# Retention stage: regrouping the LRU projection products, their weight sums and the first GDN weight sums over the token tiles

A Trainium2 kernel in raw Bass, reviewed for correctness before it was run.

## The reference

~~~python
import math
import jax, jax.numpy as jnp
from jax import lax
import numpy as np
D_MODEL = 1024
BATCH = 1
SEQ = 1024
DEPTH = 1
PLE_DIM = 256
BRANCH_WIDTH = D_MODEL // 2
HEAD_DIM = 128
RET_HEADS = BRANCH_WIDTH // HEAD_DIM
GDN_HEADS = BRANCH_WIDTH // HEAD_DIM
LRU_WIDTH = BRANCH_WIDTH
LRU_BLOCKS = 8
LRU_C = 8.0
CONV_WIDTH = 4
CHUNK = 64
N_BRANCHES = 3
ROPE_BASE = 10000.0
N_EXPERTS = 64
TOP_K = 8
N_GROUPS = 8
TOPK_GROUPS = 4
EXPERT_FF = 256
SHARED_FF = 256
ROUTED_SCALE = 2.5
MOE_BLOCK = 256
LN_EPS = 1e-5
DN_ALPHA = (2 * DEPTH) ** 0.25
DN_BETA = (8 * DEPTH) ** -0.25
IN_SPLITS = (BRANCH_WIDTH, BRANCH_WIDTH, BRANCH_WIDTH, BRANCH_WIDTH,
             3 * BRANCH_WIDTH, BRANCH_WIDTH, GDN_HEADS, GDN_HEADS,
             LRU_WIDTH, LRU_WIDTH,
             N_BRANCHES * D_MODEL)
D_IN = sum(IN_SPLITS)
kernel_name = 'hybrid_ret_gdn_rglru_moe_deepnorm'
def layer_norm(x, g, b):
    xf = x.astype(jnp.float32)
    mu = xf.mean(-1, keepdims=True)
    var = jnp.square(xf - mu).mean(-1, keepdims=True)
    return ((xf - mu) * lax.rsqrt(var + LN_EPS) * g + b).astype(x.dtype)
def causal_dwconv(x, w):
    c = x.shape[-1]
    return lax.conv_general_dilated(x, w[:, None, :].astype(x.dtype), window_strides=(1,),
                                    padding=[(w.shape[0] - 1, 0)],
                                    dimension_numbers=('NWC', 'WIO', 'NWC'), feature_group_count=c)
def to_chunks(t):
    b, s, h, d = t.shape
    return t.reshape(b, s // CHUNK, CHUNK, h, d).transpose(0, 3, 1, 2, 4)
def from_chunks(t):
    b, h, n, c, d = t.shape
    return t.transpose(0, 2, 3, 1, 4).reshape(b, n * c, h, d)
def rotary(x):
    s, d = x.shape[1], x.shape[-1]
    inv_freq = ROPE_BASE ** (-jnp.linspace(0.0, 1.0, d // 2, dtype=jnp.float32))
    ang = jnp.arange(s, dtype=jnp.float32)[:, None] * inv_freq[None, :]
    cos = jnp.cos(ang)[None, :, None, :]
    sin = jnp.sin(ang)[None, :, None, :]
    x1, x2 = x[..., : d // 2], x[..., d // 2:]
    return jnp.concatenate([x1 * cos - x2 * sin, x2 * cos + x1 * sin], axis=-1)
def l2norm(x):
    return x * lax.rsqrt(jnp.sum(x * x, axis=-1, keepdims=True) + 1e-6)
def retention(q, k, v):
    b, s, h, dk = q.shape
    log_gamma = jnp.log1p(-jnp.exp2(-5.0 - jnp.arange(h, dtype=jnp.float32)))
    q = rotary(q)
    k = rotary(k) * (dk ** -0.5)
    qc, kc, vc = to_chunks(q), to_chunks(k), to_chunks(v)
    pos = jnp.arange(CHUNK, dtype=jnp.float32)
    diff = pos[:, None] - pos[None, :]
    causal = diff >= 0
    intra_decay = jnp.where(causal, jnp.exp(log_gamma[:, None, None] * jnp.where(causal, diff, 0.0)), 0.0)
    scores = jnp.einsum('bhncd,bhnmd->bhncm', qc, kc) * intra_decay[None, :, None]
    o_intra = jnp.einsum('bhncm,bhnmv->bhncv', scores, vc)
    q_decay = jnp.exp(log_gamma[:, None] * (pos + 1.0))[None, :, :, None]
    k_decay = jnp.exp(log_gamma[:, None] * (CHUNK - 1.0 - pos))[None, :, :, None]
    chunk_decay = jnp.exp(log_gamma * CHUNK)[None, :, None, None]
    def step(state, xs):
        q_n, k_n, v_n = xs
        o_n = jnp.einsum('bhcd,bhdv->bhcv', q_n * q_decay, state)
        state = state * chunk_decay + jnp.einsum('bhcd,bhcv->bhdv', k_n * k_decay, v_n)
        return state, o_n
    state0 = jnp.zeros((b, h, dk, v.shape[-1]), jnp.float32)
    _, o_inter = lax.scan(step, state0, (jnp.moveaxis(qc, 2, 0), jnp.moveaxis(kc, 2, 0), jnp.moveaxis(vc, 2, 0)))
    return from_chunks(o_intra + jnp.moveaxis(o_inter, 0, 2))
def gated_delta_rule(q, k, v, beta, log_alpha):
    b, s, h, dk = q.shape
    q = q * (dk ** -0.5)
    qc, kc, vc = to_chunks(q), to_chunks(k), to_chunks(v)
    bc = to_chunks(beta[..., None])[..., 0]
    gc = jnp.cumsum(to_chunks(log_alpha[..., None])[..., 0], axis=-1)
    lower = jnp.tril(jnp.ones((CHUNK, CHUNK), bool))
    strict = jnp.tril(jnp.ones((CHUNK, CHUNK), bool), -1)
    gdiff = gc[..., :, None] - gc[..., None, :]
    decay = jnp.where(lower, jnp.exp(jnp.where(lower, gdiff, 0.0)), 0.0)
    kb = kc * bc[..., None]
    a_strict = jnp.where(strict, jnp.einsum('bhncd,bhnmd->bhncm', kb, kc) * decay, 0.0)
    t_mat = a_strict + jnp.eye(CHUNK, dtype=jnp.float32)
    u = lax.linalg.triangular_solve(t_mat, vc * bc[..., None], left_side=True, lower=True, unit_diagonal=True)
    w = lax.linalg.triangular_solve(t_mat, kb * jnp.exp(gc)[..., None], left_side=True, lower=True, unit_diagonal=True)
    qk = jnp.einsum('bhncd,bhnmd->bhncm', qc, kc) * decay
    q_dec = qc * jnp.exp(gc)[..., None]
    k_dec = kc * jnp.exp(gc[..., -1:] - gc)[..., None]
    g_last = jnp.exp(gc[..., -1])[..., None, None]
    def step(state, xs):
        u_n, w_n, qk_n, qd_n, kd_n, gl_n = xs
        v_new = u_n - jnp.einsum('bhcd,bhdv->bhcv', w_n, state)
        o_n = jnp.einsum('bhcd,bhdv->bhcv', qd_n, state) + jnp.einsum('bhcm,bhmv->bhcv', qk_n, v_new)
        state = state * gl_n + jnp.einsum('bhcd,bhcv->bhdv', kd_n, v_new)
        return state, o_n
    xs = (jnp.moveaxis(u, 2, 0), jnp.moveaxis(w, 2, 0), jnp.moveaxis(qk, 2, 0),
          jnp.moveaxis(q_dec, 2, 0), jnp.moveaxis(k_dec, 2, 0), jnp.moveaxis(g_last, 2, 0))
    state0 = jnp.zeros((b, h, dk, v.shape[-1]), jnp.float32)
    _, o = lax.scan(step, state0, xs)
    return from_chunks(jnp.moveaxis(o, 0, 2))
def rg_lru(x, w_r, b_r, w_i, b_i, lam):
    b, s, wdt = x.shape
    xb = x.reshape(b, s, LRU_BLOCKS, wdt // LRU_BLOCKS)
    r = jax.nn.sigmoid(jnp.einsum('bsgi,gij->bsgj', xb, w_r.astype(jnp.float32)).reshape(b, s, wdt) + b_r)
    i = jax.nn.sigmoid(jnp.einsum('bsgi,gij->bsgj', xb, w_i.astype(jnp.float32)).reshape(b, s, wdt) + b_i)
    log_a = -LRU_C * r * jax.nn.softplus(-lam.astype(jnp.float32))
    a = jnp.exp(log_a)
    gated_in = jnp.sqrt(-jnp.expm1(2.0 * log_a)) * (i * x)
    def combine(left, right):
        a1, h1 = left
        a2, h2 = right
        return a1 * a2, a2 * h1 + h2
    _, h = lax.associative_scan(combine, (a, gated_in), axis=1)
    return h
def hybrid_mixer(h, w_in, b_in, ret_norm_g, ret_norm_b, gdn_conv_w, gdn_a_log, gdn_dt_bias, gdn_norm_g,
                 lru_conv_w, lru_conv_b, lru_w_r, lru_b_r, lru_w_i, lru_b_i, lru_lambda, w_branch, w_out):
    b, s, d = h.shape
    f32 = jnp.float32
    split_at = [int(c) for c in np.cumsum(IN_SPLITS)[:-1]]
    (rq, rk, rv, rg, gqkv, gg, gb, ga, lx, lg, mg) = jnp.split(h @ w_in + b_in, split_at, axis=-1)
    o_ret = retention(rq.astype(f32).reshape(b, s, RET_HEADS, HEAD_DIM),
                      rk.astype(f32).reshape(b, s, RET_HEADS, HEAD_DIM),
                      rv.astype(f32).reshape(b, s, RET_HEADS, HEAD_DIM))
    mu = o_ret.mean(-1, keepdims=True)
    var = jnp.square(o_ret - mu).mean(-1, keepdims=True)
    o_ret = ((o_ret - mu) * lax.rsqrt(var + LN_EPS)).reshape(b, s, BRANCH_WIDTH) * ret_norm_g + ret_norm_b
    y_ret = jax.nn.silu(rg.astype(f32)) * o_ret
    qkv = jax.nn.silu(causal_dwconv(gqkv, gdn_conv_w)).astype(f32)
    gq, gk, gv = jnp.split(qkv, 3, axis=-1)
    q = l2norm(gq.reshape(b, s, GDN_HEADS, HEAD_DIM))
    k = l2norm(gk.reshape(b, s, GDN_HEADS, HEAD_DIM))
    v = gv.reshape(b, s, GDN_HEADS, HEAD_DIM)
    beta = jax.nn.sigmoid(gb.astype(f32))
    log_alpha = -jnp.exp(gdn_a_log.astype(f32)) * jax.nn.softplus(ga.astype(f32) + gdn_dt_bias)
    o_gdn = gated_delta_rule(q, k, v, beta, log_alpha)
    o_gdn = o_gdn * lax.rsqrt(jnp.mean(o_gdn * o_gdn, axis=-1, keepdims=True) + 1e-6) * gdn_norm_g
    y_gdn = (o_gdn * jax.nn.silu(gg.astype(f32).reshape(b, s, GDN_HEADS, HEAD_DIM))).reshape(b, s, BRANCH_WIDTH)
    xc = (causal_dwconv(lx, lru_conv_w) + lru_conv_b).astype(f32)
    y_lru = jax.nn.gelu(lg.astype(f32)) * rg_lru(xc, lru_w_r, lru_b_r, lru_w_i, lru_b_i, lru_lambda)
    branches = jnp.stack([y_ret, y_gdn, y_lru], axis=2).astype(h.dtype)
    branches = jnp.einsum('bsnw,nwd->bsnd', branches, w_branch)
    gates = jax.nn.sigmoid(mg.reshape(b, s, N_BRANCHES, d))
    return jnp.sum(gates * branches, axis=2) @ w_out
def swiglu(x, w_gu, w_down):
    gate, up = jnp.split(x @ w_gu, 2, axis=-1)
    return (jax.nn.silu(gate) * up) @ w_down
def routed_experts(xt, eidx, gw, w_gu, w_down):
    n, d = xt.shape
    e = w_gu.shape[0]
    k = eidx.shape[1]
    a = n * k
    flat_e = eidx.reshape(-1)
    flat_t = jnp.repeat(jnp.arange(n, dtype=jnp.int32), k)
    flat_w = gw.reshape(-1).astype(xt.dtype)
    order = jnp.argsort(flat_e)
    se = flat_e[order]
    counts = jnp.zeros((e,), jnp.int32).at[flat_e].add(1)
    starts = jnp.cumsum(counts) - counts
    padded = (counts + MOE_BLOCK - 1) // MOE_BLOCK * MOE_BLOCK
    pends = jnp.cumsum(padded)
    pstarts = pends - padded
    dest = pstarts[se] + jnp.arange(a, dtype=jnp.int32) - starts[se]
    n_blocks = -(-a // MOE_BLOCK) + e
    rows = n_blocks * MOE_BLOCK
    row_tok = jnp.full((rows,), n, jnp.int32).at[dest].set(flat_t[order])
    row_w = jnp.zeros((rows,), xt.dtype).at[dest].set(flat_w[order])
    blk_start = jnp.arange(n_blocks, dtype=jnp.int32) * MOE_BLOCK
    blk_e = jnp.minimum(jnp.searchsorted(pends, blk_start, side='right'), e - 1).astype(jnp.int32)
    x_pad = jnp.concatenate([xt, jnp.zeros((1, d), xt.dtype)], axis=0)
    def block(acc, inp):
        tok, wt, ex = inp
        y = swiglu(x_pad[tok], w_gu[ex], w_down[ex])
        return acc.at[tok].add((y * wt[:, None]).astype(acc.dtype)), None
    out, _ = lax.scan(block, jnp.zeros((n + 1, d), xt.dtype),
                      (row_tok.reshape(n_blocks, MOE_BLOCK), row_w.reshape(n_blocks, MOE_BLOCK), blk_e))
    return out[:n]
def moe(x, router_w, router_b, exp_w_gu, exp_w_down, sh_w_gu, sh_w_down):
    b, s, d = x.shape
    xt = x.reshape(b * s, d)
    n = xt.shape[0]
    scores = jax.nn.sigmoid((xt @ router_w).astype(jnp.float32))
    sel = scores + router_b.astype(jnp.float32)
    grp_score = lax.top_k(sel.reshape(n, N_GROUPS, N_EXPERTS // N_GROUPS), 2)[0].sum(-1)
    _, gidx = lax.top_k(grp_score, TOPK_GROUPS)
    gmask = jax.nn.one_hot(gidx, N_GROUPS, dtype=jnp.float32).sum(1) > 0
    emask = jnp.repeat(gmask, N_EXPERTS // N_GROUPS, axis=1)
    _, eidx = lax.top_k(jnp.where(emask, sel, -jnp.inf), TOP_K)
    gw = jnp.take_along_axis(scores, eidx, axis=1)
    gw = gw / jnp.sum(gw, axis=-1, keepdims=True) * ROUTED_SCALE
    routed = routed_experts(xt, eidx, gw, exp_w_gu, exp_w_down)
    shared = swiglu(xt, sh_w_gu, sh_w_down)
    return (routed + shared).reshape(b, s, d)
def setup_inputs(seed: int = 0) -> dict:
    key = jax.random.key(seed)
    ks = iter(jax.random.split(key, 40))
    L, D, W, H = DEPTH, D_MODEL, BRANCH_WIDTH, GDN_HEADS
    nrm = lambda shape, scale: jax.random.normal(next(ks), shape, jnp.float32) * scale
    gain = lambda shape: 1.0 + nrm(shape, 0.02)
    dt = jnp.exp(jax.random.uniform(next(ks), (L, H), jnp.float32, math.log(0.001), math.log(0.1)))
    a0 = jax.random.uniform(next(ks), (L, LRU_WIDTH), jnp.float32, 0.9, 0.999)
    a_base = a0 ** (1.0 / LRU_C)
    return {
        'x': nrm((BATCH, SEQ, D), 1.0),
        'p': nrm((DEPTH, BATCH, SEQ, PLE_DIM), 1.0),
        'ln_in_g': gain((D,)),
        'ln_in_b': nrm((D,), 0.02),
        'w_in': nrm((L, D, D_IN), D ** -0.5),
        'b_in': nrm((L, D_IN), 0.02),
        'ret_norm_g': gain((L, W)),
        'ret_norm_b': nrm((L, W), 0.02),
        'gdn_conv_w': nrm((L, CONV_WIDTH, 3 * W), CONV_WIDTH ** -0.5),
        'gdn_a_log': jnp.log(jax.random.uniform(next(ks), (L, H), jnp.float32, 1.0, 16.0)),
        'gdn_dt_bias': dt + jnp.log(-jnp.expm1(-dt)),
        'gdn_norm_g': gain((L, HEAD_DIM)),
        'lru_conv_w': nrm((L, CONV_WIDTH, LRU_WIDTH), CONV_WIDTH ** -0.5),
        'lru_conv_b': nrm((L, LRU_WIDTH), 0.02),
        'lru_w_r': nrm((L, LRU_BLOCKS, LRU_WIDTH // LRU_BLOCKS, LRU_WIDTH // LRU_BLOCKS), (LRU_WIDTH // LRU_BLOCKS) ** -0.5),
        'lru_b_r': nrm((L, LRU_WIDTH), 0.02),
        'lru_w_i': nrm((L, LRU_BLOCKS, LRU_WIDTH // LRU_BLOCKS, LRU_WIDTH // LRU_BLOCKS), (LRU_WIDTH // LRU_BLOCKS) ** -0.5),
        'lru_b_i': nrm((L, LRU_WIDTH), 0.02),
        'lru_lambda': jnp.log(a_base) - jnp.log1p(-a_base),
        'w_branch': nrm((L, N_BRANCHES, W, D), W ** -0.5),
        'w_out': nrm((L, D, D), D ** -0.5 * DN_BETA),
        'ln1_g': gain((L, D)),
        'ln1_b': nrm((L, D), 0.02),
        'router_w': nrm((L, D, N_EXPERTS), D ** -0.5),
        'router_b': nrm((L, N_EXPERTS), 0.01),
        'exp_w_gu': nrm((L, N_EXPERTS, D, 2 * EXPERT_FF), D ** -0.5),
        'exp_w_down': nrm((L, N_EXPERTS, EXPERT_FF, D), EXPERT_FF ** -0.5 * DN_BETA),
        'sh_w_gu': nrm((L, D, 2 * SHARED_FF), D ** -0.5),
        'sh_w_down': nrm((L, SHARED_FF, D), SHARED_FF ** -0.5 * DN_BETA),
        'ple_w_e': nrm((L, PLE_DIM, D), PLE_DIM ** -0.5 * DN_BETA),
        'ple_w_g': nrm((L, D, D), D ** -0.5),
        'ple_b_g': nrm((L, D), 0.02),
        'ln2_g': gain((L, D)),
        'ln2_b': nrm((L, D), 0.02),
    }
def reference(x, p, ln_in_g, ln_in_b, w_in, b_in, ret_norm_g, ret_norm_b, gdn_conv_w, gdn_a_log, gdn_dt_bias,
              gdn_norm_g, lru_conv_w, lru_conv_b, lru_w_r, lru_b_r, lru_w_i, lru_b_i, lru_lambda, w_branch, w_out,
              ln1_g, ln1_b, router_w, router_b, exp_w_gu, exp_w_down, sh_w_gu, sh_w_down, ple_w_e, ple_w_g,
              ple_b_g, ln2_g, ln2_b):
    h = layer_norm(x, ln_in_g, ln_in_b)
    for l in range(DEPTH):
        mix = hybrid_mixer(h, w_in[l], b_in[l], ret_norm_g[l], ret_norm_b[l], gdn_conv_w[l], gdn_a_log[l],
                           gdn_dt_bias[l], gdn_norm_g[l], lru_conv_w[l], lru_conv_b[l], lru_w_r[l], lru_b_r[l],
                           lru_w_i[l], lru_b_i[l], lru_lambda[l], w_branch[l], w_out[l])
        h = layer_norm(DN_ALPHA * h + mix, ln1_g[l], ln1_b[l])
        ffn = moe(h, router_w[l], router_b[l], exp_w_gu[l], exp_w_down[l], sh_w_gu[l], sh_w_down[l])
        ple = jax.nn.sigmoid(h @ ple_w_g[l] + ple_b_g[l]) * (p[l].astype(h.dtype) @ ple_w_e[l])
        h = layer_norm(DN_ALPHA * h + ffn + ple, ln2_g[l], ln2_b[l])
    return h
_drawn_inputs = setup_inputs
def setup_inputs(seed=0):
    import zlib
    import numpy as np
    out = dict(_drawn_inputs(seed))
    spreads = {}
    factors = {'ret_norm_g': 3.495,
     'ret_norm_b': 3.008,
     'gdn_norm_g': 3.996,
     'lru_b_r': 28.074,
     'lru_b_i': 27.242,
     'ple_b_g': 30.666,
     'ln2_g': 7.539,
     'ln2_b': 7.802}
    for name, (base, spread) in spreads.items():
        noise = np.random.default_rng([zlib.crc32(name.encode()), seed]).standard_normal(out[name].shape)
        drawn = base * np.exp(spread * noise) if base else spread * noise
        out[name] = __import__('jax').numpy.asarray(drawn.astype(out[name].dtype))
    for name, factor in factors.items():
        out[name] = (out[name] * factor).astype(out[name].dtype)
    return out
~~~

## The kernel before

This version passed the check below.

Parts that the change does not touch are left out, as marked.

~~~python
import math
from contextlib import ExitStack
import numpy as np
import concourse.bass as bass
from concourse import mybir
F32 = mybir.dt.float32
I32 = mybir.dt.int32
ALU = mybir.AluOpType
ACT = mybir.ActivationFunctionType
AX = mybir.AxisListType
P = 128
SEQ = 1024
D = 1024
NT = SEQ // P
KD = D // P
W = 512
H = 4
CH = W // P
HALF = 512
HP = P // 2
NE = 64
FF = 256
OVB = NE
NBLK = 2 * NE + OVB
RING = 5
PADR = 2 * P
QD = D // 4
QC = QD // 32
SLOTS_AT = 5
TOPK = 8
NG = 8
GS = NE // NG
PLE = 256
LEVELS = 7
LN_EPS = 1e-5
ALPHA = 2.0 ** 0.25
LRU_C = 8.0
ROUTED_SCALE = 2.5
C_RQ, C_RK, C_RV, C_RG = 0, W, 2 * W, 3 * W
C_QKV = 4 * W
C_GG = C_QKV + 3 * W
C_BA = C_GG + W
C_LX = C_BA + 2 * H
C_LG = C_LX + W
C_MG = C_LG + W
COLS = {}
# ... lines 47 to 54 left out
N_COLS = _col_plan()
CONSTS = {}
# ... lines 57 to 68 left out
PLACES = place_order()
# ... lines 70 to 79 left out
N_CONSTS = _const_plan()
GAMMA = [1.0 - 2.0 ** (-5 - h) for h in range(H)]
# ... lines 82 to 127 left out
ARENA = 53000
def build(nc, a, out):
    ctx = ExitStack()
    with ctx:
        stage_sems = []
        def sem(name):
            stage_sems.append(nc.alloc_semaphore(name=name))
            return stage_sems[-1]
        A = ctx.enter_context(nc.sbuf_tensor("arena", [P, ARENA], F32))
        PS = ctx.enter_context(nc.psum_tensor("banks", [P, 8, 512], F32))
        h_d = nc.dram_tensor("h_scratch", (P, NT, D), F32).ap()
        gb_d = nc.dram_tensor("row_scratch", (2 * NT * H, P), F32).ap()
        hx_d = nc.dram_tensor("hx_scratch", (SEQ + PADR, D), F32).ap()
        hp_d = nc.dram_tensor("hp_scratch", (SEQ + PADR, D), F32).ap()
        gt_d = nc.dram_tensor("gt_scratch", (SEQ + PADR, NE), F32).ap()
        acc_d = nc.dram_tensor("acc_scratch", (SEQ + PADR, D), F32).ap()
        slot_d = nc.dram_tensor("slot_scratch", (NBLK * P, 1), F32).ap()
        y_d = {n: nc.dram_tensor(f"y_{n}_scratch", (P, CH, SEQ), F32).ap() for n in ("ret", "lru")}
# ... lines 146 to 168 left out
        r_w = [nc.alloc_semaphore(name=f"r_w{i}") for i in range(2)]
        r_par = nc.alloc_semaphore(name="r_par")
        g_w = [nc.alloc_semaphore(name=f"g_w{i}") for i in range(3)]
        o_w = [nc.alloc_semaphore(name=f"o_w{i}") for i in range(2)]
        h_saved = nc.alloc_semaphore(name="h_saved")
        ret_saved = nc.alloc_semaphore(name="ret_saved")
        pads_in = nc.alloc_semaphore(name="pads_in")
        R_RING = base + 3 * NT * W + CH * SEQ
        PADS = SEQ + 4
        G_RING = base + 3 * CH * PADS + 2 * NT * W
        G_Y = G_RING + 2 * KD * W
        L_RAW = ARENA - CH * PADS - CH * SEQ
        L_YL = ARENA - CH * SEQ
        O_W = ARENA - KD * D
        r_ring = [carve(KD * W, R_RING + i * KD * W).rearrange("p (k n) -> p k n", k=KD) for i in range(2)]
        bias3 = carve(3 * W, R_RING + 2 * KD * W)
        QUNITS = 6
        q_slot = [carve(KD * 2 * P, R_RING + i * KD * 2 * P).rearrange("p (k n) -> p k n", k=KD) for i in range(2)]
        QT_SUMS = [carve(4 * HALF, G_RING + i * 4 * HALF).rearrange("p (k s) -> p k s", k=4) for i in range(4)]
        QW_SUMS = [[carve(4 * P, at + i * 4 * P).rearrange("p (k n) -> p k n", k=4) for i in range(4)]
# ... lines 189 to 193 left out
        R_GROUPS = (C_RQ, C_RK, C_RV, C_RG, C_LX, C_LG)
# ... lines 195 to 238 left out
        RT = [carve(4 * HALF, L_RAW + i * 4 * HALF).rearrange("p (k s) -> p k s", k=4) for i in (2, 0, 1, 3)]
        LS = [carve(W, at).rearrange("p (k n) -> p k n", k=4) for at in (top[0], R_RING + 2 * KD * W + 2 * W)]
        assert top[0] + W <= L_RAW
        RS = {1: [carve(2 * W, temps_end - 8 * W + i * 2 * W).rearrange("p (k n) -> p k n", k=4) for i in range(4)],
              2: [yr.rearrange("p c s -> p (c s)")[:, i * 2 * W:(i + 1) * 2 * W].rearrange("p (k n) -> p k n", k=4) for i in range(4)]}
        RGS = [[carve(W, temps_end - 8 * W + (4 * u + i) * W).rearrange("p (k n) -> p k n", k=4) for i in range(4)] for u in range(2)]
# ... lines 245 to 278 left out
        RG_AT = 2 * 4 * 7
        RG_CB = 2 * 4 * 9
        L_AT, L_CB, L_WS = RG_AT + 2 * 7, RG_CB + 2 * 8, 16
        Q_AT, Q_CB, Q_WS, Q_TS = L_AT + 4 * 7, L_CB + 4 * 8, L_WS + 4 * 4, 4
        Q_ALL = Q_AT + 7 * QUNITS
# ... lines 284 to 329 left out
        def ret_tensor(pe):
# ... lines 331 to 347 left out
            pe.wait_ge(r_w[0], 16)
            for j in range(8):
                if j + 1 < NT:
                    turn_tile(j + 1)
                pe.wait_ge(a_hT, 2 * j + 2)
                freed(j - 2)
                project_tokens(pe, r_ring[0], j % 2, j).then_inc(r_job, 1)
            def product(n, lhs, rhs, width):
                if n >= 4:
                    pe.wait_ge(r_cb, combined(n - 4))
                for k in range(4):
                    last = nc.tensor.matmul(PS[:, 4 + n % 4, 0:width], lhs(k), rhs(k), start=(k == 0), stop=(k == 3))
                last.then_inc(r_p, 1)
            def seven(n, tok, tsum, wq, wsum, s0, put):
                put(n, tok(0, 0), wq(0, 0))
                pe.wait_ge(r_s, s0 + 2)
                pe.wait_ge(r_t, 2)
                put(n + 1, tsum(1), wsum(1))
                put(n + 2, tok(1, 0), wq(0, 1))
                pe.wait_ge(r_s, s0 + 3)
                pe.wait_ge(r_t, 3)
                put(n + 3, tsum(2), wsum(2))
                put(n + 4, tsum(0), wsum(0))
                pe.wait_ge(r_t, 4)
                put(n + 5, tsum(3), wq(1, 1))
                pe.wait_ge(r_s, s0 + 4)
                put(n + 6, tok(1, 1), wsum(3))
            for g in (1, 2):
                pe.wait_ge(r_w[g % 2], 16 * (g // 2 + 1))
                for i in range(4):
                    rows = slice(i * P, (i + 1) * P)
                    seven(28 * (g - 1) + 7 * i, lambda j, half: tok_quarter(j, half)[:, :, rows], lambda x: RT[x][:, :, rows],
                          lambda c, j: in_quarter(r_ring[g % 2], c, j, 0, W // 2), lambda x: RS[g][x], 4 * (g - 1),
                          lambda n, x, y: product(n, lambda k: x[:, k, :], lambda k: y[:, k, :], W // 2))
            pe.wait_ge(r_w[1], 32)
            for u in range(2):
                seven(RG_AT + 7 * u, tok_quarter, lambda x: RT[x],
                      lambda c, j: in_quarter(r_ring[1], c, j, 2 * u * P, P), lambda x: RGS[u][x], 8 + 4 * u,
                      lambda n, x, y: product(n, lambda k: y[:, k, :], lambda k: x[:, k, :], HALF))
            def lru_steps(first, end):
                for step in range(first, end):
                    n, k = divmod(step, 4)
                    u, idx = divmod(n, 7)
                    if k == 0:
                        if idx == 0 and u % 2 == 0:
                            pe.wait_ge(r_w[u // 2], 48)
                        if n < 2:
                            pe.wait_ge(r_evD, 7 + n)
                        else:
                            pe.wait_ge(r_cb, combined(L_AT + n - 2))
                        if idx in (1, 3, 6):
                            pe.wait_ge(r_s, L_WS + 4 * u + {1: 2, 3: 3, 6: 4}[idx])
                    w = (l_quarter(u, 0, 0), LS[1], l_quarter(u, 0, 1), l_quarter(u, 1, 0), LS[0], l_quarter(u, 1, 1), l_quarter(u, 0, 1))[idx]
                    tok = (tok_quarter(0, 0), RT[1], tok_quarter(1, 0), RT[2], RT[0], RT[3], tok_quarter(1, 1))[idx]
                    last = nc.tensor.matmul(PS[:, n % 2, :], w[:, k, :], tok[:, k, :], start=(k == 0), stop=(k == 3))
                    if k == 3:
                        last.then_inc(r_p, 1)
            def turned_out(t):
                pe.wait_ge(r_on, t + 1)
                if t:
                    pe.wait_ge(r_yt, t)
                for hh in range(H):
                    hs = slice(hh * P, (hh + 1) * P)
                    last = nc.tensor.transpose(PS[:, 7, hs], on_r[:, hs], ident)
                last.then_inc(r_to, 1)
            def tile_in(t):
                pe.wait_ge(r_rot, t + 1)
                if t:
                    pe.wait_ge(r_qT, t)
                    pe.wait_ge(r_kT, t)
                for hh in range(H):
                    last = nc.tensor.transpose(PS[:, 2, hh * P:(hh + 1) * P], qr[:, hh * P:(hh + 1) * P], ident)
                last.then_inc(r_tq, 1)
                for hh in range(H):
                    last = nc.tensor.transpose(PS[:, 3, hh * P:(hh + 1) * P], kr[:, hh * P:(hh + 1) * P], ident)
                last.then_inc(r_tk, 1)
                if t == NT - 1:
                    return
                if t:
                    pe.wait_ge(r_S, t)
                else:
                    pe.wait_ge(r_cb, RG_CB + 16)
                for hh in range(H):
                    hs = slice(hh * P, (hh + 1) * P)
                    last = nc.tensor.matmul(PS[:, 6, hs], kd_r[:, hs], v3[:, t, hs], start=True, stop=True)
                last.then_inc(r_dS, 1)
            tile_in(0)
            for t in range(NT):
                lru_steps(14 * t, 14 * t + 4)
                pe.wait_ge(r_qT, t + 1)
                pe.wait_ge(r_kT, t + 1)
                if t:
                    pe.wait_ge(r_sT, t)
                for hh in range(H):
                    hs = slice(hh * P, (hh + 1) * P)
                    last = nc.tensor.matmul(PS[:, 4, hs], kTs[:, hs], qTs[:, hs], start=True, stop=True)
                last.then_inc(r_sc, 1)
                if t:
                    turned_out(t - 1)
                lru_steps(14 * t + 4, 14 * t + 8)
                pe.wait_ge(r_sT, t + 1)
                if t:
                    pe.wait_ge(r_qTd, t + 1)
                    pe.wait_ge(r_S, t)
                    pe.wait_ge(r_on, t)
                for hh in range(H):
                    hs = slice(hh * P, (hh + 1) * P)
                    last = nc.tensor.matmul(PS[:, 5, hs], sT[:, hs], v3[:, t, hs], start=True, stop=(t == 0))
                    if t:
                        last = nc.tensor.matmul(PS[:, 5, hs], qTd[:, hs], S_r[t % 2][:, hs], start=False, stop=True)
                last.then_inc(r_o, 1)
                lru_steps(14 * t + 8, 14 * t + 12)
                if t + 1 < NT:
                    tile_in(t + 1)
                lru_steps(14 * t + 12, 14 * t + 14)
            turned_out(NT - 1)
        def ret_scalar(act):
            act.dma_start(ident, a["consts"][:, 0:P]).then_inc(a_id, 16)
            for i, name in enumerate(("ln_in_g", "ln_in_b")):
                act.dma_start(gb16[i * KD:(i + 1) * KD, :], a[name].rearrange("(k p) -> k p", p=P)).then_inc(a_gb16, 16)
            act.wait_ge(a_gbt, 1)
            nc.scalar.activation(gb_col, PS[:, 0, 0:2 * KD], ACT.Copy).then_inc(a_gbt, 1)
            act.wait_ge(a_gbt, 2)
            for i in range(2 * NT):
                t, j = i // 2, i % 2
                act.wait_ge(a_tp, i + 1)
                for c in range(4):
                    k = 4 * j + c
                    last = nc.scalar.activation(hT[:, k, t * P:(t + 1) * P], PS[:, 4 + i % 4, c * P:(c + 1) * P], ACT.Identity,
                                                bias=gb_col[:, KD + k:KD + k + 1], scale=gb_col[:, k:k + 1])
                last.then_inc(a_hT, 1)
                if i == 1:
                    act.dma_start(g_row_in, row("ln_in_g", 0, D)).then_inc(a_gb, 16)
                    act.dma_start(b_row_in, row("ln_in_b", 0, D)).then_inc(a_gb, 16)
                if i == 5:
                    act.dma_start(cst[:, P:N_CONSTS], a["consts"][:, P:N_CONSTS]).then_inc(a_par, 16)
                    act.dma_start(cols, a["cols"]).then_inc(a_par, 16)
            act.wait_ge(a_par, 32)
            act.wait_ge(pads_in, 144)
            def lru_moved(u, c, half):
                ch, need = 2 * u + c, 3
                if u == 1 and c == 1 and half:
                    need = 4
                elif u >= 2:
                    need = 4 if (u, c, half) in ((2, 0, 0), (2, 0, 1), (2, 1, 0)) else 5
                act.wait_ge(r_p, L_AT + 21 + need + 1)
                act.wait_ge(r_cb, L_CB + 8 * min(u, 2) + 8)
                if u == 3:
                    act.wait_ge(r_cb, L_CB + 24 + {(0, 0): 3, (0, 1): 8, (1, 0): 7, (1, 1): 5}[c, half])
                if u < 2:
                    nc.scalar.activation(raw_l[:, ch, 3 + half * HALF:3 + (half + 1) * HALF], l_out(u, c, half),
                                         ACT.Identity, bias=col("b_lx", ch)).then_inc(r_evA, 1)
                else:
                    nc.scalar.activation(yl[:, ch - CH, half * HALF:(half + 1) * HALF], l_out(u, c, half),
                                         ACT.Gelu_apprx_tanh, bias=col("b_lg", ch - CH)).then_inc(r_evA, 1)
            for u in range(2):
                for c, half, done in ((0, 0, 3), (1, 1, 5), (1, 0, 7), (0, 1, 8)):
                    act.wait_ge(r_cb, RG_CB + 8 * u + done)
                    ysl = yr[:, 2 * u + c, half * HALF:(half + 1) * HALF]
                    nc.scalar.activation(ysl, ysl, ACT.Silu, bias=col("b_rg", 2 * u + c)).then_inc(r_evA, 1)
            def turned(t):
                act.wait_ge(r_tq, t + 1)
                if t:
                    act.wait_ge(r_sc, t)
                    act.wait_ge(r_qTd, t)
                nc.scalar.activation(qTs, PS[:, 2, :], ACT.Copy).then_inc(r_qT, 1)
                act.wait_ge(r_tk, t + 1)
                nc.scalar.activation(kTs, PS[:, 3, :], ACT.Copy).then_inc(r_kT, 1)
            def tile_out(t):
                act.wait_ge(r_to, t + 1)
                if t:
                    act.wait_ge(r_y, t)
                for hh in range(H):
                    hs = slice(hh * P, (hh + 1) * P)
                    last = nc.scalar.activation(yt[:, hs], PS[:, 7, hs], ACT.Identity,
                                                bias=col("ret_b", hh), scale=col("ret_g", hh))
                last.then_inc(r_yt, 1)
            turned(0)
            for t in range(NT):
                if t:
                    tile_out(t - 1)
                if t + 1 < NT:
                    turned(t + 1)
            for u in range(2):
                for c in range(2):
                    for half in range(2):
                        lru_moved(u, c, half)
            for c in range(2):
                for half in range(2):
                    lru_moved(2, c, half)
            tile_out(NT - 1)
            for c, half in ((1, 1), (0, 0), (1, 0), (0, 1)):
                lru_moved(3, c, half)
        def q_weight_sums(v, u, which):
            def wq(c, j):
                return in_quarter(q_slot[u % 2], c, j, 0, P)
            W1, W2, W3, W4 = QW_SUMS[u]
            v.wait_ge(g_w[u % 2], 16 * (u // 2 + 1))
            for x in which:
                if x == 1:
                    nc.vector.tensor_tensor(W1, wq(1, 0), wq(1, 1), ALU.add).then_inc(r_s, 1)
                elif x == 2:
                    v.wait_ge(r_s, Q_WS + 4 * u + 1)
# ... lines 551 to 556 left out
        def ret_vector(v):
# ... lines 558 to 654 left out
                link(nc.vector.tensor_tensor(db[g - 1], b[:, W // 2:W], b[:, 0:W // 2], ALU.subtract))
            evacuate(NT - 3)
            affine(NT - 1)
            evacuate(NT - 2)
            token_sums()
            evacuate(NT - 1)
            for g in (1, 2):
                for i in range(4):
                    token_pair(g, i)
                    if i == 1:
                        if g == 1:
                            token_weight_sums(2)
                        else:
                            rg_weight_sums()
            v.wait_ge(a_par, 32)
            v.wait_ge(r_evD, 8)
            v.wait_ge(r_cb, RG_CB)
            def rotate(t):
                cos_t = const("cos")[:, t * 64:(t + 1) * 64]
                sin_t = const("sin")[:, t * 64:(t + 1) * 64]
                if t:
                    v.wait_ge(r_tk, t)
                    v.wait_ge(r_dS, t)
                for src, dst in ((q3, qr), (k3, kr)):
                    x4 = src[:, t, :].rearrange("p (h_in f c) -> p h_in f c", h_in=H, f=2)
                    d4 = dst.rearrange("p (h_in f c) -> p h_in f c", h_in=H, f=2)
                    a4 = ta.rearrange("p (h_in f c) -> p h_in f c", h_in=H, f=2)
                    b4 = tb.rearrange("p (h_in f c) -> p h_in f c", h_in=H, f=2)
                    cb = cos_t.unsqueeze(1).broadcast_to([P, H, 64])
                    sb_ = sin_t.unsqueeze(1).broadcast_to([P, H, 64])
                    nc.vector.tensor_tensor(a4[:, :, 0, :], x4[:, :, 0, :], cb, ALU.mult)
                    nc.vector.tensor_tensor(a4[:, :, 1, :], x4[:, :, 1, :], cb, ALU.mult)
                    nc.vector.tensor_tensor(b4[:, :, 0, :], x4[:, :, 1, :], sb_, ALU.mult)
                    link(nc.vector.tensor_tensor(b4[:, :, 1, :], x4[:, :, 0, :], sb_, ALU.mult))
                    nc.vector.tensor_tensor(d4[:, :, 0, :], a4[:, :, 0, :], b4[:, :, 0, :], ALU.subtract)
                    link(nc.vector.tensor_tensor(d4[:, :, 1, :], a4[:, :, 1, :], b4[:, :, 1, :], ALU.add))
                nc.vector.tensor_tensor(heads(kd_r), heads(kr), per_head(const("rkdec")), ALU.mult).then_inc(r_rot, 1)
            def lru_weight_sums(u, which):
                S1, S2 = LS
                v.wait_ge(r_w[u // 2], 48)
                for x in which:
                    if x == 1:
                        if u:
                            v.wait_ge(r_p, L_AT + 7 * (u - 1) + 5)
                        nc.vector.tensor_tensor(S1, l_quarter(u, 1, 0), l_quarter(u, 1, 1), ALU.add).then_inc(r_s, 1)
                    elif x == 2:
                        v.wait_ge(r_s, L_WS + 4 * u + 1)
                        if u:
                            v.wait_ge(r_p, L_AT + 7 * (u - 1) + 2)
                        else:
                            v.wait_ge(r_cb, L_CB)
                        nc.vector.tensor_tensor(S2, S1, l_quarter(u, 0, 0), ALU.subtract).then_inc(r_s, 1)
                    elif x == 3:
                        nc.vector.tensor_tensor(l_quarter(u, 1, 0), l_quarter(u, 0, 0), l_quarter(u, 1, 0),
                                                ALU.subtract).then_inc(r_s, 1)
                    else:
                        v.wait_ge(r_s, L_WS + 4 * u + 2)
                        v.wait_ge(r_p, L_AT + 7 * u + 3)
                        nc.vector.tensor_tensor(l_quarter(u, 0, 1), l_quarter(u, 0, 1), S2, ALU.subtract).then_inc(r_s, 1)
            def lru_added(u, idx):
                n, at = L_AT + 7 * u + idx, L_CB + 8 * u
                def add(need, dst, src):
                    v.wait_ge(r_p, n + 1)
                    v.wait_ge(r_cb, at + need)
                    nc.vector.tensor_tensor(dst, src, PS[:, (n - L_AT) % 2, :], ALU.add).then_inc(r_cb, 1)
                def out(c, half):
                    return l_out(u, c, half)
                if idx == 0:
                    v.wait_ge(r_p, n + 1)
                    v.wait_ge(r_cb, at)
                    v.wait_ge(r_rot, 2 * u + 1)
                    nc.vector.tensor_copy(out(0, 0), PS[:, (n - L_AT) % 2, :]).then_inc(r_cb, 1)
                elif idx == 1:
                    add(1, out(0, 1), out(0, 0))
                elif idx == 2:
                    add(2, out(0, 0), out(0, 0))
                elif idx == 3:
                    v.wait_ge(r_rot, 2 * u + 2)
                    add(2, out(1, 0), out(0, 1))
                elif idx == 4:
                    add(4, out(1, 1), out(1, 0))
                    add(4, out(0, 1), out(0, 1))
                elif idx == 5:
                    add(5, out(1, 0), out(1, 0))
                else:
                    add(6, out(0, 1), out(0, 1))
            rotate(0)
            rg_unit(0)
            lru_weight_sums(0, (1,))
            rg_unit(1)
            lru_weight_sums(0, (2, 3))
            for t in range(NT):
                u, odd = t // 2, t % 2
                v.wait_ge(r_qT, t + 1)
                if t:
                    v.wait_ge(r_o, t)
                nc.vector.tensor_tensor(qTd, qTs, const("rqdec"), ALU.mult).then_inc(r_qTd, 1)
                lru_added(u, 3 if odd else 0)
                v.wait_ge(r_sc, t + 1)
                nc.vector.tensor_tensor(sT, PS[:, 4, :], const("rmask"), ALU.mult).then_inc(r_sT, 1)
                if t + 1 < NT:
                    v.wait_ge(r_dS, t + 1)
                    for hh in range(H):
                        hs = slice(hh * P, (hh + 1) * P)
                        if t == 0:
                            last = nc.vector.tensor_copy(S_r[1][:, hs], PS[:, 6, hs])
                        else:
                            last = nc.vector.scalar_tensor_tensor(S_r[(t + 1) % 2][:, hs], S_r[t % 2][:, hs],
                                                                  GAMMA[hh] ** P, PS[:, 6, hs], ALU.mult, ALU.add)
                    link(last)
                    last = nc.vector.memset(stat4[:, 0:1], 0.0)
                    last.then_inc(r_S, 1)
                    v.wait_ge(r_S, t + 1)
                if odd:
                    lru_added(u, 4)
                if t + 1 < NT:
                    rotate(t + 1)
                v.wait_ge(r_o, t + 1)
                mean, var, rs = stat4[:, 0:H], stat4[:, H:2 * H], stat4[:, 2 * H:3 * H]
                link(nc.vector.tensor_reduce(mean, heads(PS[:, 5, :]), AX.X, ALU.add))
                link(nc.vector.tensor_scalar(mean, mean, 1.0 / P, None, ALU.mult))
                link(nc.vector.tensor_tensor(heads(cen), heads(PS[:, 5, :]), per_head(mean), ALU.subtract))
                link(nc.vector.tensor_tensor(sq_r, cen, cen, ALU.mult))
                nc.vector.tensor_reduce(var, heads(sq_r), AX.X, ALU.add).then_inc(r_var, 1)
                if not odd:
                    lru_added(u, 1)
                lru_added(u, 5 if odd else 2)
                v.wait_ge(r_rstd, 2 * (t + 1))
                if t:
                    v.wait_ge(r_to, t)
                nc.vector.tensor_tensor(heads(on_r), heads(cen), per_head(rs), ALU.mult).then_inc(r_on, 1)
                if odd:
                    lru_added(u, 6)
                    if u < 3:
                        lru_weight_sums(u + 1, (1, 2, 3))
                else:
                    lru_weight_sums(u, (4,))
                if t == NT - 2:
                    q_weight_sums(v, 0, (1, 2, 3, 4))
        def ret_gpsimd(pool):
            nc.gpsimd.memset(nhalf, -0.5).then_inc(a_rstd, 1)
            pool.wait_ge(a_rstd, 1)
            for t in range(NT):
                rstd_tile(pool, rstd_in, mv_in, t, a_stat, a_rstd, 1)
            nc.gpsimd.memset(zero, 0.0).then_inc(a_zero, 1)
            pool.wait_ge(a_pad, 32)
            nc.gpsimd.tensor_scalar(pad_id[:, P:2 * P], pad_id[:, P:2 * P], float(P), None, ALU.add).then_inc(a_zero, 1)
            var, rs = stat4[:, H:2 * H], stat4[:, 2 * H:3 * H]
            for t in range(NT):
                pool.wait_ge(r_var, t + 1)
                nc.gpsimd.tensor_scalar(rs, var, 1.0 / P, LN_EPS, ALU.mult, ALU.add).then_inc(r_rstd, 1)
                pool.wait_ge(r_rstd, 2 * t + 1)
                nc.gpsimd.tensor_tensor(rs, rs, nhalf[:, 0:H], ALU.pow).then_inc(r_rstd, 1)
                pool.wait_ge(r_yt, t + 1)
                pool.wait_ge(r_evA, 8)
                ysl = yr[:, :, t * P:(t + 1) * P]
                nc.gpsimd.tensor_tensor(ysl, heads(yt), ysl, ALU.mult).then_inc(r_y, 1)
        def softplus_start(v, link, z, tmp, n, out_sem):
            link(nc.vector.tensor_scalar(tmp[:, 0, 0:n], z, -1.0, None, ALU.mult))
            nc.vector.tensor_tensor(tmp[:, 0, 0:n], tmp[:, 0, 0:n], z, ALU.min).then_inc(out_sem, 1)
        def softplus_end(link, z, tmp, n):
            e, w, w2, q = (tmp[:, i, 0:n] for i in (1, 2, 3, 4))
            link(nc.vector.tensor_scalar(w, e, 2.0, None, ALU.add))
            link(nc.vector.reciprocal(w, w))
            link(nc.vector.tensor_tensor(w, w, e, ALU.mult))
            link(nc.vector.tensor_tensor(w2, w, w, ALU.mult))
            link(nc.vector.tensor_scalar(q, w2, 1.0 / 17, None, ALU.mult))
            for c in (15, 13, 11, 9, 7, 5, 3):
                link(nc.vector.scalar_tensor_tensor(q, q, 1.0 / c, w2, ALU.add, ALU.mult))
            link(nc.vector.scalar_tensor_tensor(q, q, 1.0, w, ALU.add, ALU.mult))
            link(nc.vector.tensor_scalar(q, q, 2.0, None, ALU.mult))
            link(nc.vector.scalar_tensor_tensor(q, z, 0.0, q, ALU.max, ALU.add))
            return q
        region()
        QT = 3 * CH
        raw = carve(QT * PADS).rearrange("p (c s) -> p c s", c=QT)
        kbg, vb = (tok3(carve(NT * W)) for _ in range(2))
        assert top[0] == G_RING and R_RING + KD * W <= G_RING
        X, Xt, yg = (carve(NT * W) for _ in range(3))
        X, Xt = tok3(X), tok3(Xt)
        assert top[0] == G_Y + NT * W
        yg = yg.rearrange("p (c s) -> p c s", c=CH)
        mark = top[0]
        top[0] = base + QT * PADS
        ctmp = [carve(SEQ) for _ in range(2)]
        wri = carve(2 * CH * P).rearrange("p (g c n) -> p g c n", g=2, c=CH)
        rows_sb = carve(W)
        assert top[0] <= R_RING
        top[0] = G_Y
        th, rg, ig, xc = (carve(SEQ) for _ in range(4))
        conv_out = [(xc, th)[c % 2] for c in range(CH)]
        rate_th = [(th, xc)[c % 2] for c in range(CH)]
        q_u, bsum, bpart = carve(HALF), carve(QT), carve(2 * QT)
        assert top[0] <= L_RAW
        (l_par, l_chain, l_z, l_exp, l_lam, l_xc, l_gate, l_gev, l_mz, l_th, l_a, l_in, l_sq,
         l_y) = (sem("l_" + n) for n in (
             "par", "chain", "z", "exp", "lam", "xc", "gate", "gev", "mz", "th", "a", "in", "sq", "y"))
        l_st = [sem(f"l_stored{c}") for c in range(2)]
        top[0] = mark
        E, eg, kbT, Bt = ([carve(W) for _ in range(2)] for _ in range(4))
        assert top[0] <= L_YL
        kd = tok3(carve(NT * W, L_YL))
        Pm, nwT, vnew, sq, on = E, eg, kbT, Bt[0], E
        HB = H * HP
        Xc = carve(NT * HB, mark + 2 * W).rearrange("p (t c) -> p t c", t=NT)
        Xtc = Xt[:, :, 0:HB]
        S = [X[:, i, :] for i in range(2)]
        M_W0 = G_RING + 2 * W
        M_SLOT = (KD + CH) * 2 * P
        m_slot0 = carve(M_SLOT, M_W0)
        m_wg, m_wb = ([nc.alloc_semaphore(name=f"m_w{n}{i}") for i in range(2)] for n in "gb")
        wmg_v = [w_in[:, C_MG + n * D:C_MG + (n + 1) * D].rearrange("(k p) c -> p k c", p=P) for n in range(3)]
        wbr_v = [a["w_branch"][n].rearrange("(k p) c -> p k c", p=P) for n in range(3)]
        ORDER = (1, 0, 2)
        PAIRS = KD // 2
        UNITS = PAIRS * 3
        def mix_weights(sp, slot, i):
            n, cs = ORDER[i // PAIRS], slice(i % PAIRS * 2 * P, (i % PAIRS + 1) * 2 * P)
            sp.dma_start(slot[:, 0:KD * 2 * P].rearrange("p (k c) -> p k c", k=KD), wmg_v[n][:, :, cs]).then_inc(m_wg[i % 2], 16)
            sp.dma_start(slot[:, KD * 2 * P:M_SLOT].rearrange("p (k c) -> p k c", k=CH), wbr_v[n][:, :, cs]).then_inc(m_wb[i % 2], 16)
        top[0] = CONSTS["rmask"][0]
        ones_g, negm = carve(P), carve(P)
        unit = carve(16)
        wba = carve(KD * 2 * H).rearrange("p (k n) -> p k n", k=KD)
        gba, ssn, rn = (carve(NT * 2 * H).rearrange("p (t n) -> p t n", t=NT) for _ in range(3))
        small = carve(14 * 32).rearrange("p (i n) -> p i n", i=14)
        row_cols = small[:, 3:5, :].rearrange("p i n -> p (i n)")
# ... lines 882 to 899 left out
        BY_BLOCK = (LEVELS - 2) * NT
        (c_wT, c_wTc, c_vn, c_vnc, c_o, c_dS, c_S, c_sq, c_ss, c_rs, c_on, c_to, c_y) = (sem("c_" + n) for n in (
            "wT", "wTc", "vn", "vnc", "o", "dS", "S", "sq", "ss", "rs", "on", "to", "y"))
        LEAD = 3
        GATE_AT = {1: (3,), 3: (4,), 5: (5,), NT - 1: (6,), NT: (7,)}
        CONVS = tuple(range(QT - 2)) + (QT - 1, QT - 2)
# ... lines 906 to 1311 left out
        def gdn_vector(v):
# ... lines 1313 to 1435 left out
            q_added(0, 4)
            q_weight_sums(v, 1, (1, 2))
            lru_factors()
            q_added(0, 5)
            q_weight_sums(v, 1, (3, 4))
            lru_conv(0)
            q_added(0, 6)
            for u in range(1, CH + 1):
                q_added(u, 1)
                conv(2 * u - 2)
                q_added(u, 2)
                q_weight_sums(v, u + 1, (1, 2))
                q_added(u, 3)
                conv(2 * u - 1)
# ... lines 1450 to 1452 left out
                if u < CH:
                    lru_conv(u)
                q_weight_sums(v, u + 1, (3, 4))
                q_added(u, 6)
                lru_scan(u - 1)
# ... lines 1458 to 1627 left out
        BS = [carve(2 * P).rearrange("p (k c) -> p k c", k=2) for _ in range(4)]
# ... lines 1629 to 1632 left out
        BT = [[carve(CH * HALF // 2, at + i * CH * HALF // 2).rearrange("p (k s) -> p k s", k=2) for i in range(4)]
# ... lines 1634 to 1637 left out
        WS = [take(4 * P).rearrange("p (k c) -> p k c", k=4) for _ in range(4)]
        sg = {(c, half): take(HALF) for c in range(2) for half in range(2)}
        assert G_Y + CH * SEQ <= O_W
        TS = [carve(4 * HALF, O_W + i * 4 * HALF).rearrange("p (k s) -> p k s", k=4) for i in (2, 0, 1, 3)]
# ... lines 1642 to 1647 left out
        BLOCKS = ((0, 0), (1, 1), (1, 0), (0, 1))
# ... lines 1649 to 1874 left out
        with nc.Block() as block:
# ... lines 1876 to 1918 left out
            E_GU = R2 + 3264
# ... lines 1920 to 1922 left out
            E_ROWS = E_GU + KD * 2 * FF + 2 * D
            G = take(NT * NE)
# ... lines 1925 to 1949 left out
            PPAIRS = NT // 2
            PU = 2 * PPAIRS
            CQ = HALF // 2
            PT = [carve(4 * P, CONSTS["level"][0] + i * 4 * P).rearrange("p (k s) -> p k s", k=4) for i in range(4)]
            pu = [carve(CQ, CONSTS["level"][0] + 2 * D + i * CQ) for i in range(2)]
            E_SPILL = E_ROWS + 2 * 7 * QD + 4 * NE
            PW = {x: carve(4 * CQ, at).rearrange("p (k n) -> p k n", k=4)
                  for x, at in ((1, E_SPILL), (2, E_SPILL + 4 * CQ), (4, R3 + 4 * HALF))}
            assert E_SPILL + 8 * CQ <= R3 and CONSTS["level"][0] + 2 * D + 2 * CQ <= CONSTS["ranks"][0]
            GU, DN = KD * 2 * FF, 2 * D
            NS = NE - 1
# ... lines 1961 to 1969 left out
            X_SIZE = KD * 224
# ... lines 1971 to 1991 left out
            OS = {i: carve(4 * HALF, at).rearrange("p (k n) -> p k n", k=4) for i, at in ((1, G_Y), (2, G_Y + 4 * HALF), (4, E_ROWS))}
# ... lines 1993 to 1995 left out
            OPAIRS = NT // 2
            O_IDX = (0, 2, 4, 1, 3, 5, 6)
            O_DONE = {0: 1, 2: 2, 4: 4, 1: 5, 3: 7, 5: 9, 6: 11}
# ... lines 1999 to 2025 left out
            ON_DVE = 2
# ... lines 2027 to 2046 left out
            def landed(r, second):
                return sum(16 * ((groups(q) if second else 4) + 1) for q in range(r % 2, r + 1, 2) if more(q) or not second)
            def chunks(r):
                return sum(2 if more(q) else 1 for q in range(r))
            def pair(r):
                return 2 * (r % 3)
            def singles(r):
                return sum(not more(q) for q in range(r))
            def table(eng, ap, i, most):
                return eng.value_load(ap[0:1, bass.ds(i, 1)], min_val=0, max_val=most)
# ... lines 2057 to 2164 left out
            def _(pe):
# ... lines 2166 to 2289 left out
                GATE_ADDED = (1, 2, 3, 4, 7, 8, 9)
# ... lines 2291 to 2395 left out
                for r in range(NS):
                    n = place_rows(r)
                    if r == 1:
                        pe.wait_ge(f_pr, 2 * NT)
                    if not more(r):
                        hidden_columns(r)
                    if r + 1 < NS:
# ... lines 2403 to 2443 left out
            def _(act):
# ... lines 2445 to 2502 left out
                for r in range(NS):
# ... lines 2504 to 2512 left out
                    if r:
                        outputs(r - 1)
                    if not more(r):
                        act.wait_ge(x_ht, singles(r) + 1)
                        if r >= 2:
# ... lines 2518 to 3075 left out
def kernel(**inputs):
# ... lines 3077 to 3080 left out
    a = {n: nc.dram_tensor(f"in_{n}", x.shape, F32, kind="ExternalInput").ap() for n, x in arrays.items()}
    out = nc.dram_tensor("out", (1, SEQ, D), F32, kind="ExternalOutput").ap()
# ... lines 3083 to 3086 left out
~~~

## The change

The seven products of each LRU unit were spread as 14 matmuls per token tile, so one product was split across a tile boundary. The change gives even tiles four whole products (idx 0 to 3) and odd tiles three (idx 4 to 6), and moves the additions on the Vector engine to match. A unit's weight sums now start with that unit, after `qTd`, instead of at the end of the previous tile. The sums for the first q unit are split over tiles 4 and 6 to spread the Vector work.

~~~diff
--- before.py
+++ after.py
@@ -432,9 +432,10 @@
                     last = nc.tensor.matmul(PS[:, 6, hs], kd_r[:, hs], v3[:, t, hs], start=True, stop=True)
                 last.then_inc(r_dS, 1)
             tile_in(0)
             for t in range(NT):
-                lru_steps(14 * t, 14 * t + 4)
+                at = 28 * (t // 2) + 16 * (t % 2)
+                lru_steps(at, at + 4)
                 pe.wait_ge(r_qT, t + 1)
                 pe.wait_ge(r_kT, t + 1)
                 if t:
                     pe.wait_ge(r_sT, t)
@@ -443,9 +444,9 @@
                     last = nc.tensor.matmul(PS[:, 4, hs], kTs[:, hs], qTs[:, hs], start=True, stop=True)
                 last.then_inc(r_sc, 1)
                 if t:
                     turned_out(t - 1)
-                lru_steps(14 * t + 4, 14 * t + 8)
+                lru_steps(at + 4, at + 8)
                 pe.wait_ge(r_sT, t + 1)
                 if t:
                     pe.wait_ge(r_qTd, t + 1)
                     pe.wait_ge(r_S, t)
@@ -455,12 +456,13 @@
                     last = nc.tensor.matmul(PS[:, 5, hs], sT[:, hs], v3[:, t, hs], start=True, stop=(t == 0))
                     if t:
                         last = nc.tensor.matmul(PS[:, 5, hs], qTd[:, hs], S_r[t % 2][:, hs], start=False, stop=True)
                 last.then_inc(r_o, 1)
-                lru_steps(14 * t + 8, 14 * t + 12)
+                lru_steps(at + 8, at + 12)
                 if t + 1 < NT:
                     tile_in(t + 1)
-                lru_steps(14 * t + 12, 14 * t + 14)
+                if t % 2 == 0:
+                    lru_steps(at + 12, at + 16)
             turned_out(NT - 1)
         def ret_scalar(act):
             act.dma_start(ident, a["consts"][:, 0:P]).then_inc(a_id, 16)
             for i, name in enumerate(("ln_in_g", "ln_in_b")):
@@ -739,18 +741,18 @@
                 else:
                     add(6, out(0, 1), out(0, 1))
             rotate(0)
             rg_unit(0)
-            lru_weight_sums(0, (1,))
             rg_unit(1)
-            lru_weight_sums(0, (2, 3))
             for t in range(NT):
                 u, odd = t // 2, t % 2
                 v.wait_ge(r_qT, t + 1)
                 if t:
                     v.wait_ge(r_o, t)
                 nc.vector.tensor_tensor(qTd, qTs, const("rqdec"), ALU.mult).then_inc(r_qTd, 1)
-                lru_added(u, 3 if odd else 0)
+                if not odd:
+                    lru_weight_sums(u, (1, 2, 3))
+                lru_added(u, 4 if odd else 0)
                 v.wait_ge(r_sc, t + 1)
                 nc.vector.tensor_tensor(sT, PS[:, 4, :], const("rmask"), ALU.mult).then_inc(r_sT, 1)
                 if t + 1 < NT:
                     v.wait_ge(r_dS, t + 1)
@@ -764,10 +766,8 @@
                     link(last)
                     last = nc.vector.memset(stat4[:, 0:1], 0.0)
                     last.then_inc(r_S, 1)
                     v.wait_ge(r_S, t + 1)
-                if odd:
-                    lru_added(u, 4)
                 if t + 1 < NT:
                     rotate(t + 1)
                 v.wait_ge(r_o, t + 1)
                 mean, var, rs = stat4[:, 0:H], stat4[:, H:2 * H], stat4[:, 2 * H:3 * H]
@@ -775,23 +775,21 @@
                 link(nc.vector.tensor_scalar(mean, mean, 1.0 / P, None, ALU.mult))
                 link(nc.vector.tensor_tensor(heads(cen), heads(PS[:, 5, :]), per_head(mean), ALU.subtract))
                 link(nc.vector.tensor_tensor(sq_r, cen, cen, ALU.mult))
                 nc.vector.tensor_reduce(var, heads(sq_r), AX.X, ALU.add).then_inc(r_var, 1)
-                if not odd:
-                    lru_added(u, 1)
-                lru_added(u, 5 if odd else 2)
+                for idx in (5, 6) if odd else (1, 2):
+                    lru_added(u, idx)
                 v.wait_ge(r_rstd, 2 * (t + 1))
                 if t:
                     v.wait_ge(r_to, t)
                 nc.vector.tensor_tensor(heads(on_r), heads(cen), per_head(rs), ALU.mult).then_inc(r_on, 1)
-                if odd:
-                    lru_added(u, 6)
-                    if u < 3:
-                        lru_weight_sums(u + 1, (1, 2, 3))
-                else:
+                if not odd:
+                    lru_added(u, 3)
                     lru_weight_sums(u, (4,))
+                if t == 4:
+                    q_weight_sums(v, 0, (1, 2))
                 if t == NT - 2:
-                    q_weight_sums(v, 0, (1, 2, 3, 4))
+                    q_weight_sums(v, 0, (3, 4))
         def ret_gpsimd(pool):
             nc.gpsimd.memset(nhalf, -0.5).then_inc(a_rstd, 1)
             pool.wait_ge(a_rstd, 1)
             for t in range(NT):
~~~

## The check

The check is the build for the chip, then a run in the instruction-level simulator with its race detector on. The run must end, and the outputs must be finite and agree with the reference within bounds. The ways it can end:

A. it passes
B. a data race: two accesses to the same memory (SBUF, PSUM or DRAM) that nothing orders, a PSUM bank conflict among them
C. a semaphore race: a wait that different increments can meet, or an increment or clear that is not ordered with a wait and can change what the wait sees
D. deadlock or hang: instructions wait on each other for ever, whether the build finds the cycle, the simulator stops, or the run times out
E. NaN or inf turns up in an output or on the way
F. wrong values: finite, but they differ from the reference by more than the check allows
G. a read of memory that was never written or still holds another tile's data, or an access out of bounds
H. the build refuses the kernel: no space, an operand or instruction that the hardware rules do not allow, or a check of the builder such as low-precision accumulation
I. the chip stops the program with an error

## The review, before the run

**Step coverage on the PE.** `at = 28 * (t // 2) + 16 * (t % 2)` gives t=0 steps 0–15, t=1 steps 16–27, t=2 steps 28–43, and t=7 steps 100–111. All 112 steps run once and in order, and every product stays whole. `n`, the bank `n % 2` and the `r_p` totals are unchanged.

**PSUM banks 0 and 1.** A product waits `r_cb >= combined(L_AT + n - 2)`.
- On an even tile, idx 2 needs addition 0, which comes before the Vector's `r_sc` wait.
- Idx 3 needs addition 1, which follows `r_o`. PE has issued that product and `tile_in(t + 1)` by then.
- On an odd tile, idx 4 needs addition 2 and idx 5 needs addition 3, both from the previous tile. Idx 6 needs addition 4, now done before `r_sc`.

No cycle here. The additions still run 0 to 6 within a unit, so the counts `at + need` hold.

**Output reuse.** Addition 0 waits `r_rot >= 2u + 1`, and the count at t=2u is exactly that. Addition 3 waits `2u + 2`. It now runs after `rotate(t + 1)` in the even tile, so the count has been reached.

**LRU weight sums.** For u > 0, x=1 waits for idx 4 of the previous unit and x=2 for its idx 1. Idx 4 was issued in the previous odd tile and idx 1 in the even tile before it. x=4 waits for idx 2, which is done. For u=0, x=2 waits `r_cb >= L_CB`, reached after `rg_unit(1)`. PE idx 1 waits `r_s >= L_WS + 4u + 2`, and these sums precede addition 0, so the Vector does not block PE.

**Other engines.** Scalar's `turned`/`tile_out` and GpSimd's `r_var`, `r_rstd`, `r_y` chain keep their counts. `turned_out(t - 1)` still comes before idx 1 or idx 5, so `r_to` is available for `on_r`.

**`r_s`, the place of least trust.** This is one running count with fixed positions:
- Token groups g=1 and g=2 give 8, and the two rg units give 8, so `L_WS = 16`.
- The four LRU units give 16 more, so `Q_WS = L_WS + 4 * 4 = 32`.

The q sums therefore assume that all 16 LRU sums come first. Formerly `q_weight_sums(v, 0, (1, 2, 3, 4))` ran at t=6, after `lru_weight_sums(3, (4,))`. The count was then 32, and x=1 made it 33.

Now `if t == 4: q_weight_sums(v, 0, (1, 2))` runs after unit 2's last sum. Only units 0, 1 and 2 have contributed, so `r_s` = 16 + 12 = 28.
- x=1 raises it to 29, once `g_w[0]` is satisfied.
- x=2 then executes `v.wait_ge(r_s, Q_WS + 4 * u + 1)`, which is 33.
- The four missing increments are unit 3's sums. The same Vector stream issues them at t=6, behind this wait.

Every visible `r_s` increment is on a Vector instruction, and the exact positions leave no room for one elsewhere. The Vector engine waits for itself.

The other engines then run dry. PE at t=5 can finish its early work, but it soon needs `r_qTd`, `r_sT` or later additions. Unit 3's idx 1 would need `r_s >= 30`. Scalar and GpSimd follow, starved of `r_qTd` and `r_var`. `Q_WS` is not touched by the change.

Had the wait been passable, the two early increments would also have shifted unit 3. Its x=2 wait (29) and PE's idx 1 wait (30) could then be met by q sums. That is secondary, since the Vector stops first.

**Earlier failures considered.** x=1 at t=4 reads `q_slot[0]`, which lies in ring 0. Units 0 and 1 have finished with it, and `g_w[0]` guards the load. The destination `QW_SUMS[0]` has its base in a line left out, so an overlap with something live at t=4 cannot be fully excluded. No shapes, dtypes or numerics change.

Chances: A 3%, B 3%, C 2%, D 89%, E 0%, F 1%, G 1%, H 1%, I 0%.

Forecast: D.

## The result

The version deadlocked.

~~~text
DeadlockException: Deadlock detected!
simulate(): machine quiescent with 8 timeline(s) still parked — deadlock:
  core 0 I-101: parked on SemWait { wait: SyncWait { sync_type: semaphore, id: 154, ant_name: Some("r_y"), wait_mode: sem_ge_imm, wait_value: Some(8), wait_reg: None }, receive_overhead_ns: 0 }
  core 0 I-1091: parked on SemWait { wait: SyncWait { sync_type: semaphore, id: 145, ant_name: Some("r_sT"), wait_mode: sem_ge_imm, wait_value: Some(6), wait_reg: None }, receive_overhead_ns: 12 }
  core 0 I-4120: parked on SemWait { wait: SyncWait { sync_type: semaphore, id: 139, ant_name: Some("r_tq"), wait_mode: sem_ge_imm, wait_value: Some(7), wait_reg: None }, receive_overhead_ns: 4 }
  core 0 I-5646: parked on SemWait { wait: SyncWait { sync_type: semaphore, id: 132, ant_name: Some("r_weight_sums"), wait_mode: sem_ge_imm, wait_value: Some(33), wait_reg: None }, receive_overhead_ns: 7 }
  core 0 I-5648: parked on DeviceAcquire { device: Engine { engine: DVE, component: WAIT_STAGE }, role: OTHER, parts: DeviceParts { mask: 65535, mode: 0 } }
  core 0 I-7635: parked on SemWait { wait: SyncWait { sync_type: semaphore, id: 149, ant_name: Some("r_var"), wait_mode: sem_ge_imm, wait_value: Some(6), wait_reg: None }, receive_overhead_ns: 35 }
  core 0 I-7637: parked on DeviceAcquire { device: Engine { engine: Pool, component: WAIT_STAGE }, role: OTHER, parts: DeviceParts { mask: 65535, mode: 0 } }
  core 0 I-7639: parked on DeviceAcquire { device: Engine { engine: Pool, component: WAIT_STAGE }, role: OTHER, parts: DeviceParts { mask: 65535, mode: 0 } }
  Core 0: DVE waits for an instruction of its own.
  The program has branches, so an instruction said to be still to come may never run.
  Core 0: DVE is stuck at I-5646 (TensorTensor, kernel.py:553): r_weight_sums (Sem132) is 29 and must be >= 33. DVE I-5646 (TensorTensor, kernel.py:553) would add 1, but DVE is stuck at it; 26 more instructions would add to it.
  Core 0: PL is stuck at I-7635 (TensorScalarPtr, kernel.py:803): r_var (Sem149) is 5 and must be >= 6. DVE I-5694 (TensorReduce, kernel.py:778) would add 1, but comes 31 instructions after I-5646, where DVE is stuck; 2 more instructions would add to it.
  Core 0: ACT is stuck at I-4120 (EventSemaphore, just before kernel.py:515): r_tq (Sem139) is 6 and must be >= 7. PE I-1113 (Matmult, kernel.py:419) would add 1, but comes 19 instructions after I-1091, where PE is stuck; 1 more instruction would add to it.
[cut]
~~~

## The repair

A later version passed the same check. Against the failing version:

~~~diff
--- before.py
+++ after.py
@@ -779,22 +779,20 @@
                 for idx in (5, 6) if odd else (1, 2):
                     lru_added(u, idx)
                 v.wait_ge(r_rstd, 2 * (t + 1))
                 if t:
                     v.wait_ge(r_to, t)
                 nc.vector.tensor_tensor(heads(on_r), heads(cen), per_head(rs), ALU.mult).then_inc(r_on, 1)
                 if not odd:
                     lru_added(u, 3)
                     lru_weight_sums(u, (4,))
-                if t == 4:
-                    q_weight_sums(v, 0, (1, 2))
-                if t == NT - 2:
-                    q_weight_sums(v, 0, (3, 4))
+                if t >= NT - 2:
+                    q_weight_sums(v, 0, ((1, 2), (3, 4))[t - NT + 2])
         def ret_gpsimd(pool):
             nc.gpsimd.memset(nhalf, -0.5).then_inc(a_rstd, 1)
             pool.wait_ge(a_rstd, 1)
             for t in range(NT):
                 rstd_tile(pool, rstd_in, mv_in, t, a_stat, a_rstd, 1)
             nc.gpsimd.memset(zero, 0.0).then_inc(a_zero, 1)
             pool.wait_ge(a_pad, 32)
             nc.gpsimd.tensor_scalar(pad_id[:, P:2 * P], pad_id[:, P:2 * P], float(P), None, ALU.add).then_inc(a_zero, 1)
             var, rs = stat4[:, H:2 * H], stat4[:, 2 * H:3 * H]
~~~

## Why

**The fault.** `r_s` is a single running count whose waits use fixed positions. The tool prints it as `r_weight_sums`, and the wait value 33 ties the two names together.

The layout comes from these lines:
- `L_AT, L_CB, L_WS = RG_AT + 2 * 7, RG_CB + 2 * 8, 16` starts the LRU units at 16.
- `Q_AT, Q_CB, Q_WS, Q_TS = L_AT + 4 * 7, L_CB + 4 * 8, L_WS + 4 * 4, 4` gives `Q_WS = 32`.

So the q sums may start counting only after all four LRU units have made their four increments each.

The change broke that order with these lines:

`if t == 4:`
`q_weight_sums(v, 0, (1, 2))`

**Code order on the Vector engine.** These steps follow one another in one stream:
1. At the end of t=4, `lru_weight_sums(u, (4,))` finishes unit 2. The count is 16 + 3 * 4 = 28.
2. q sum x=1 raises it to 29.
3. q sum x=2 waits with `v.wait_ge(r_s, Q_WS + 4 * u + 1)`, which is 32 + 0 + 1 = 33. This is the waiter.
4. At t=6, `lru_weight_sums(u, (1, 2, 3))` and then `(4,)` run for unit 3. These are the four missing increments, the holder.

The waiter stands in front of the holder in the same stream, so the Vector engine waits for itself. The tool says so: "r_weight_sums (Sem132) is 29 and must be >= 33" and "DVE waits for an instruction of its own."

The tool's "26 more instructions would add to it" also fits. Unit 3 has 4 sums, and the six q units have 24, of which x=1 is done and x=2 is the stuck one. That is 4 + 22.

**The other engines are victims.**
- PE is parked on `r_sT` at 6. That is `pe.wait_ge(r_sT, t + 1)` at t=5, which the Vector's t=5 trip would raise.
- Pool needs `r_var` at 6, from the same Vector trip.
- ACT needs `r_tq` at 7. That comes from `tile_in(6)`, which PE issues at t=5 after the wait where it is stuck.
- The `r_y` wait at 8 needs Pool, which is stopped.

**The repair.** `if t >= NT - 2:` with `((1, 2), (3, 4))[t - NT + 2]` runs x=1 and x=2 at t=6, after unit 3's last sum. The count is then 32, x=1 makes it 33, and the wait of x=2 is met. This is a cure: the wait value is unchanged and the order it assumes is restored.

Moving (1, 2) from t=4 to t=6 removes the deadlock. Moving (3, 4) from t=6 to t=7 keeps the work spread; the count of `r_s` does not ask for it. Leaving all four at t=6 should serve too (not run with the new grouping).

The regrouped products, the moved additions and the later LRU weight sums have nothing to do with the fault. They remain in the version that passed.

Lowering the wait to 29 would not be a cure (not run). Unit 3's x=2 waits for 29 and PE's idx 1 of unit 3 waits for 30, and early q sums could then meet both.

**Not settled.** x=1 did run at t=4, since the count is 29. Whether `QW_SUMS[0]` was free at that point is not shown, because its base is left out and the tool text is cut.

## On a chip

It would hang on a chip too: by the Trainium skill's PSUM page the VectorE queue is strict FIFO, so the increments behind the wait can never run. The skill's hang-debugging page lists an unsatisfiable set of semaphore waits as a cause of hangs, which would show as an execution timeout. No chip run is shown.

## The review in hindsight

The review was right in letter and cause. The deciding step was to rebuild the running total of `r_s` at the new call site. It counted 16 + 12 = 28, then 29 after x=1, and compared that with `Q_WS + 4 * u + 1` = 33. The tool printed the same 29 and 33. It then checked that unit 3's sums stand behind the wait in the same Vector stream, which turned a late count into a permanent one.

It went past several changes that look riskier, the PSUM banks and the regrouped matmuls, and closed each with counts. The repaired version keeps all of them and passed.

One detail of the aftermath is off. It says Scalar is "starved of `r_qTd`". The run shows ACT at `r_tq`, and `turned(t)` does put `act.wait_ge(r_tq, t + 1)` ahead of its `r_qTd` wait. For PE the review named `r_qTd`, `r_sT` or later additions without an order; the run shows `r_sT`, which the code waits on before `r_qTd`. The detail does not affect the forecast.

## What to carry to other kernels

When several groups of work share one counting semaphore with fixed positions, the order of the groups is part of the contract. When a change moves a call earlier or later, recount the semaphore at the new place and compare it with every positional wait in the moved call, and with the other waits on that semaphore that the moved increments could now meet early. If the missing increments come later in the waiter's own engine stream, the engine waits for itself and the engines that need its later work stop behind it.
